# A change to a kernel

A Trainium2 kernel in Tile. Each change is traced through the code before it is run; then its result is given, and at the end why.

## The inputs

From the reference program:

~~~python
D_MODEL = 1024
BATCH = 1
SEQ = 256
DEPTH = 2
MEM_LEN = 256
HEAD_DIM = 64
DIFF_HEADS = 4
DIFF_QK = 32
DIFF_V = 2 * DIFF_QK
MLA_HEADS = 4
MLA_Q_RANK = 256
MLA_KV_RANK = 128
MLA_NOPE = 64
MLA_ROPE = 32
MLA_V = 64
SWA_Q_HEADS = 8
SWA_KV_HEADS = 2
SWA_GROUP = SWA_Q_HEADS // SWA_KV_HEADS
SWA_WINDOW = 128
D_MIX = DIFF_HEADS * DIFF_V + MLA_HEADS * MLA_V + SWA_Q_HEADS * HEAD_DIM
IN_SIZES = [DIFF_HEADS * 2 * DIFF_QK, DIFF_HEADS * 2 * DIFF_QK, DIFF_HEADS * DIFF_V,
            MLA_Q_RANK, MLA_KV_RANK, MLA_ROPE,
            SWA_Q_HEADS * HEAD_DIM, SWA_KV_HEADS * HEAD_DIM, SWA_KV_HEADS * HEAD_DIM]
D_IN = sum(IN_SIZES)
IN_SPLITS = [int(v) for v in np.cumsum(IN_SIZES)[:-1]]
X_HEADS = 4
X_HEAD_DIM = D_MODEL // X_HEADS
D_FF = -(-8 * D_MODEL // (3 * 256)) * 256
N_ALIBI = DIFF_HEADS + SWA_Q_HEADS
QBLK = 128
ROPE_THETA = 10000.0
EPS = 1e-6
CTX_LEN = 256
GRID_W = 64
N_HEADS = 16
HEAD_DIM_2 = D_MODEL // N_HEADS
D_FF_2 = 2816
N_MIXERS = 2
def setup_inputs(seed=0):
    out = dict(first_inputs(seed))
    for name, value in second_inputs(seed + 1).items():
        if name != "x":
            out[name + "_2"] = value
    return out
def setup_inputs(seed=0):
    import zlib
    import numpy as np
    out = dict(_drawn_inputs(seed))
    spreads = {}
    factors = {'g_mix_post': 2.783,
     'diff_head_g': 3.191,
     'mla_q_norm_g': 8.0,
     'mla_kv_norm_g': 8.0,
     'g_x_pre': 3.321,
     'g_x_post': 3.268,
     'g_ffn_pre': 3.0,
     'g_ffn_post': 4.174,
     'ctx_2': 200.0,
     'ada_b_2': 3.881,
     'na_rpb_2': 64.0,
     'c_ctx_2': 8.0}
    for name, (base, spread) in spreads.items():
        noise = np.random.default_rng([zlib.crc32(name.encode()), seed]).standard_normal(out[name].shape)
        drawn = base * np.exp(spread * noise) if base else spread * noise
        out[name] = jnp.asarray(drawn.astype(out[name].dtype))
    for name, factor in factors.items():
        out[name] = (out[name] * factor).astype(out[name].dtype)
    return out
~~~

## The kernel

This version passes the check below. Parts that the changes do not touch are left out, as marked.

~~~python
import math
from contextlib import ExitStack, contextmanager
import numpy as np
import concourse.bass as bass
import concourse.tile as tile
from concourse import mybir
from concourse._compat import with_exitstack
F32 = mybir.dt.float32
F32R = mybir.dt.float32r
BF16 = mybir.dt.bfloat16
I32 = mybir.dt.int32
AF = mybir.ActivationFunctionType
# ... lines 13 to 16 left out
P = 128
D = 1024
S = 256
NT = S // P
KD = D // P
DFF = 2816
DEPTH = 2
EPS = 1e-6
BIG = 1e30
ALPHA = (2.0 * DEPTH) ** 0.25
UNIT = 1024
# ... lines 28 to 34 stand in the diff
C_ID = 0
C_INV = C_ID + 128
C_DSC = C_INV + 16
# ... lines 38 to 77 left out
    return a, b
def urgent(f):
    def g(self, *args, **kw):
# ... lines 81 to 86 stand in the diff
        self.z = [[alloc([P, 4, S], name, F32R) for _ in range((nk + 3) // 4)] for _ in range(2)]
    def tok(self, k, t):
        return [z[k // 4][:, k % 4, t * P:(t + 1) * P] for z in self.z]
    def all(self, k):
        return [z[k // 4][:, k % 4] for z in self.z]
    def group(self, g, n, t):
        i, o = divmod(g, 4)
        return [z[i][:, o:o + n, t * P:(t + 1) * P] for z in self.z]
class Net:
    def __init__(self, ctx, tc, a):
# ... lines 97 to 99 left out
        self.pw = pool("w", bufs=NW)
        self.pwh = pool("wh", bufs=NH)
        self.pr = pool("r", bufs=NR)
        self.pf = pool("f", bufs=NF)
        self.pt = pool("gt", bufs=NP)
# ... lines 105 to 108 left out
        self.pc = pool("c", bufs=1)
# ... lines 110 to 112 left out
        self.ca = self.pc.tile([P, C_A], F32, name="ca")
        self.id = self.pc.tile([P, P], F32, name="id")
        self.one = self.pc.tile([P, P], F32, name="one")
        nc.gpsimd.memset(self.one, 1.0)
        self.pw5 = self.pc.tile([P, 4], F32, name="pw5")
        nc.gpsimd.memset(self.pw5, -0.5)
        self.x = [self.pc.tile([P, D], F32, name=f"x{t}") for t in range(NT)]
        self.tasks = []
# ... lines 121 to 126 stand in the diff
        self.ftag = tag
        for _ in range(n):
            if self.tasks:
                f = self.tasks.pop(0)[1]
                f()
                if f.__name__ == "load":
                    self.tasks.pop(0)[1]()
    def flush(self, key, tag="ps"):
        while any(t[0] == key for t in self.tasks):
            self.fill(1, tag)
    def slip(self, n=1):
        for _ in range(n):
            if self.later:
                self.later.pop(0)[1]()
    def modulated(self, l, ch):
        while any(k <= (l, ch) for k, _ in self.later):
            self.slip()
    @contextmanager
    def in_order(self):
        ins = self.nc.cur_bb.bb.instructions
        n = len(ins)
        yield
        last = {}
# ... lines 150 to 166 stand in the diff
    def r(self, shape=(P, D), name="r", dt=F32):
        return self.pr.tile(list(shape), dt, tag="r", name=self.nm(name))
    def h(self, shape, name="h", dt=F32):
        return self.ph.tile(list(shape), dt, tag="h", name=self.nm(name))
    def f(self, shape, name="f", dt=F32):
        return self.pf.tile(list(shape), dt, tag="f", name=self.nm(name))
    def junk(self):
        return self.pj.tile([P, D], BF16, tag="junk", name=self.nm("junk"))
# ... lines 175 to 181 stand in the diff
        return self.pp[tag].tile([P, 512], F32, tag=tag, name=self.nm(name))
    def bcast_row(self, src, name="g"):
        t = self.pg.tile([P, D], F32, tag="g", name=self.nm(name))
# ... lines 185 to 191 stand in the diff
    def split_w(self, w, kt, ncols, gc=None, alloc=None):
# ... lines 193 to 199 stand in the diff
        if gc is None:
            self.behind(nc.scalar.copy(H[:, 0:n], w[:, 0:n]))
            self.behind(nc.vector.tensor_tensor(out=L[:, 0:n], in0=w[:, 0:n], in1=H[:, 0:n], op=ALU.subtract))
        else:
            for k in range(kt):
                sl = slice(k * ncols, (k + 1) * ncols)
                g = self.gcol[:, gc + k:gc + k + 1]
                nc.scalar.activation(out=H[:, sl], in_=w[:, sl], func=AF.Copy, scale=g)
                nc.vector.scalar_tensor_tensor(out=L[:, sl], in0=w[:, sl], scalar=g, in1=H[:, sl], op0=ALU.mult,
                                               op1=ALU.subtract)
        return [z[:, 0:n].rearrange("p (k f) -> p k f", k=kt) for z in (H, L)]
    def unit(self, src, kt, ncols, gc=None, alloc=None):
        return self.split_w(self.load_w(src, kt, ncols), kt, ncols, gc, alloc)
    def mm3(self, out, lhs, rhs, start, stop):
        nc = self.nc
        nc.tensor.matmul(out, lhsT=lhs[0], rhs=rhs[0], start=start, stop=False)
        nc.tensor.matmul(out, lhsT=lhs[0], rhs=rhs[1], start=False, stop=False)
        nc.tensor.matmul(out, lhsT=lhs[1], rhs=rhs[0], start=False, stop=stop)
# ... lines 218 to 221 left out
    def to_hT(self, src, hT, t, mod=None, halves=(0, 1)):
        nc = self.nc
        for g in [4 * c for c in halves]:
            b = self.ps("tr", "pa")
            for k in range(4):
                nc.tensor.transpose(b[:, k * P:(k + 1) * P], src[:, (g + k) * P:(g + k + 1) * P], self.id)
            bv = b.rearrange("p (k q) -> p k q", k=4)
            if mod is not None:
                m = self.h([P, 4, P], "mod")
                for k in range(4):
                    A, B = mod[0][:, g + k:g + k + 1], mod[1][:, g + k:g + k + 1]
                    if g == 0:
                        nc.vector.tensor_scalar(out=m[:, k], in0=bv[:, k], scalar1=A, scalar2=B, op0=ALU.mult,
                                                op1=ALU.add)
                    else:
                        nc.scalar.activation(out=m[:, k], in_=bv[:, k], func=AF.Identity, scale=A, bias=B)
                bv = m
            self.hl(hT.group(g, 4, t), bv)
    def xstat(self, banks, lhs, src, c0, ncols, K, toks=(0, 1), last=0, lo=None, gc=None, nxt=None):
# ... lines 241 to 243 left out
        def part(i, g, u, cs=None):
            for k in range(g[1]):
                kk = g[0] + k
                for c in cs or range(nb):
                    cw = min(512, ncols - c * 512)
                    o = lo[i] if lo else 0
                    self.mm3(banks[i][c][:, o:o + cw], lhs(kk, toks[i]), [z[:, k, c * 512:c * 512 + cw] for z in u],
                             kk == 0, kk == K - 1)
        load = lambda g, alloc=None: self.unit(src[g[0] * P:(g[0] + g[1]) * P, c0:c0 + ncols], g[1], ncols,
                                               None if gc is None else gc + g[0], alloc)
        n = max(0, len(groups) - last)
        for g in groups[:n]:
            u = load(g)
            for i in range(len(toks)):
                part(i, g, u)
        held = [(g, load(g, self.hold(i))) for i, g in enumerate(groups[n:])]
        if nxt:
            self.nxt = nxt()
        for i in range(len(toks)):
# ... lines 263 to 270 stand in the diff
                for k0 in range(0, KD, kp)]
    def wstat(self, rhs, units, j, out):
        ks = [(k0 + k, u, k) for k0, kt, u in units for k in range(kt)]
        for i, (kk, u, k) in enumerate(ks):
            self.mm3(out, [z[:, k, j * P:(j + 1) * P] for z in u], rhs(kk), i == 0, i == len(ks) - 1)
    def rstd(self, ms, n, mult=None, add=None):
        nc = self.nc
        r = self.s(n, "rstd")
        m = self.s(n, "mse")
        if mult is not None:
            nc.gpsimd.tensor_scalar(out=m, in0=ms, scalar1=mult, scalar2=EPS, op0=ALU.mult, op1=ALU.add)
        elif add is not None:
            nc.gpsimd.tensor_scalar(out=m, in0=ms, scalar1=add, scalar2=EPS, op0=ALU.add, op1=ALU.add)
        else:
            nc.gpsimd.tensor_scalar(out=m, in0=ms, scalar1=EPS, scalar2=None, op0=ALU.add)
# ... lines 286 to 296 stand in the diff
        return self.rstd(ms, NT)
    def row_of(self, cols, r=None):
        nc = self.nc
        b = self.ps("row", "pa")
        for t in range(NT):
            d = self.h([P, P], "diag")
            nc.vector.tensor_scalar(out=d, in0=self.id, scalar1=cols[:, t:t + 1], scalar2=None, op0=ALU.mult)
# ... lines 304 to 308 left out
    def rms_post(self, banks, g):
        nc = self.nc
        for t in range(NT):
            ms = self.s(2, "ms")
            for c in range(2):
                sl = slice(c * 512, (c + 1) * 512)
                nc.scalar.activation(out=self.junk()[:, sl], in_=banks[t][c], func=AF.Square,
                                     scale=1.0 / 32, accum_out=ms[:, c:c + 1])
                nc.vector.tensor_tensor(out=banks[t][c], in0=banks[t][c], in1=g[:, sl], op=ALU.mult)
            r = self.rstd(ms[:, 0:1], 1, add=ms[:, 1:2])
            for c in range(2):
                sl = slice(c * 512, (c + 1) * 512)
                nc.vector.scalar_tensor_tensor(out=self.x[t][:, sl], in0=banks[t][c], scalar=r, in1=self.x[t][:, sl],
                                               op0=ALU.mult, op1=ALU.add)
    def proj_out(self, lhs, src, K, last=LAST, nxt=None):
        banks = [[self.ps("acc") for _ in range(2)] for _ in range(NT)]
        self.xstat(banks, lhs, src, 0, D, K, (0, 1), last, nxt=nxt)
        return banks
    def gate_unit(self, w_in, c, k0, gc=None):
        w = self.pw.tile([P, UNIT], F32, tag="w", name=self.nm("w"))
        wv = w.rearrange("p (k g f) -> p k g f", k=2, g=2)
        for i in range(2):
            self.nc.sync.dma_start(out=wv[:, :, i],
                                   in_=w_in[k0 * P:(k0 + 2) * P, i * DFF + c * 256:i * DFF + c * 256 + 256]
                                   .rearrange("(k p) f -> p k f", p=P))
        return self.split_w(w, 2, 512, None if gc is None else gc + k0)
    def gate_up(self, hT, w_in, c, rs=None, gc=None, tag="pf", first=None, mid=None):
        nc = self.nc
        bs = [self.ps("gu", tag) for _ in range(NT)]
        def part(k0, u, t):
            for k in range(2):
                self.mm3(bs[t], hT.tok(k0 + k, t), [z[:, k] for z in u], k0 + k == 0, k0 + k == KD - 1)
        if first:
            for t in range(NT):
                for i, u in enumerate(first):
                    part(2 * i, u, t)
        for k0 in range(2 * len(first or ()), KD, 2):
            u = self.gate_unit(w_in, c, k0, gc)
            for t in range(NT):
# ... lines 348 to 374 stand in the diff
            for c in cs:
                self.mm3(acc[t][c], [z[:, k % 2, t * P:(t + 1) * P] for z in gT],
                         [z[:, 0, c * 512:(c + 1) * 512] for z in u], k == 0, k == DFF // P - 1)
# ... lines 378 to 424 stand in the diff
        self.sin = self.pc.tile([P, NT, 16], F32, name="sin")
        ang = self.s(32, "ang")
        n = self.s(32, "angn")
        for t in range(NT):
            nc.vector.tensor_scalar(out=ang[:, t * 16:(t + 1) * 16], in0=self.ca[:, C_INV:C_INV + 16],
                                    scalar1=pf[:, t:t + 1], scalar2=None, op0=ALU.mult)
        magic = 12582912.0
        nc.vector.tensor_scalar(out=n, in0=ang, scalar1=1.0 / (2 * math.pi), scalar2=magic, op0=ALU.mult, op1=ALU.add)
        nc.vector.tensor_scalar(out=n, in0=n, scalar1=magic, scalar2=None, op0=ALU.subtract)
# ... lines 434 to 436 left out
        for c in (p1, p2, p3):
            nc.vector.scalar_tensor_tensor(out=ang, in0=n, scalar=-c, in1=ang, op0=ALU.mult, op1=ALU.add)
        pi = float(np.nextafter(np.float32(math.pi), np.float32(0)))
        nc.vector.tensor_scalar(out=ang, in0=ang, scalar1=pi, scalar2=-pi, op0=ALU.min, op1=ALU.max)
        nc.scalar.activation(out=self.sin.rearrange("p t f -> p (t f)"), in_=ang, func=AF.Sin)
# ... lines 442 to 448 stand in the diff
        nc.sync.dma_start(out=pr, in_=a["positions"].broadcast_to([P, S]))
        mask = self.h([P, NT, S], "swam")
        nc.sync.dma_start(out=mask, in_=a["const_b"][:, 0:512].rearrange("p (t s) -> p t s", t=NT))
        di = self.h([P, NT, S], "disti", I32)
        for t in range(NT):
            nc.gpsimd.tensor_tensor(out=di[:, t], in0=pr, in1=self.posc[:, t:t + 1].broadcast_to([P, S]), op=ALU.subtract)
        nc.scalar.activation(out=self.dist[:, 0], in_=di, func=AF.Abs)
        nc.gpsimd.tensor_tensor(out=self.dist[:, 1], in0=self.dist[:, 0], in1=mask, op=ALU.add)
    def exp_t(self, out, in_, mn, acc):
# ... lines 458 to 460 left out
        b = self.ps("tr", "pa")
# ... lines 462 to 474 left out
    def pair(self, src, dst, pr, ts=(0, 1)):
        nc = self.nc
        b = self.ps("tr", "pa")
# ... lines 478 to 481 left out
        sl = slice(ts[0] * P, (ts[-1] + 1) * P)
# ... lines 483 to 496 left out
    def l1(self, shape, name):
        return self.pl.tile(list(shape), F32, tag=name, name=self.nm(name))
    def mix(self, l):
        nc, a = self.nc, self.a
# ... lines 501 to 512 stand in the diff
        nc.sync.dma_start(out=gm[:, 384:448], in_=a["diff_head_g"][l:l + 1].broadcast_to([P, 64]))
        lp = self.h([P, 4, 32], "lp")
# ... lines 515 to 519 left out
        bv = [self.ps("val") for _ in range(NT)]
        for k0 in range(0, KD, 2):
# ... lines 522 to 558 left out
            tr = self.ps("tr", "pa")
# ... lines 560 to 591 left out
        mv = self.l1([P, NT, 256], "mv")
# ... lines 593 to 624 left out
                tr = self.ps("tr", "pa")
# ... lines 626 to 660 left out
            b = self.ps("ms", "pf")
# ... lines 662 to 762 left out
        def turn(key):
            pts = []
            for p in st[key]:
                pt = self.h([P, 512], "pt")
                self.transpose_p(p, pt)
                pts.append(pt)
            st[key] = pts
# ... lines 770 to 782 left out
        banks = self.proj_out(mT.tok, a["w_out"][l], KD)
# ... lines 784 to 818 left out
        ts = [("mem0", start)]
# ... lines 820 to 825 left out
        w_in, w_out = a["ffn_w_in_2"][0, 0], a["ffn_w_out_2"][0, 0]
        def load():
            self.craw = [self.f([P, D], "ctx") for _ in range(NT)]
            for t in range(NT):
                nc.sync.dma_start(out=self.craw[t], in_=a["ctx_2"][0, t * P:(t + 1) * P, :])
# ... lines 831 to 837 left out
        def up(c):
            self.cgT = self.gate_T(self.gate_up(self.cT, w_in, c, tag=self.ftag))
# ... lines 840 to 862 left out
        ts = [("ctx", start)]
# ... lines 864 to 868 left out
        hT = HT(self, "hT")
        rs = self.rms_pre(self.x, hT)
# ... lines 871 to 928 left out
        banks = self.proj_out(oT.tok, a["w_xo"][l], KD)
# ... lines 930 to 933 left out
        hT = HT(self, "hT")
        r = self.rms_pre(self.x, hT)
        rs = self.s(NT, "rh"), self.s(NT, "rr")
# ... lines 937 to 939 left out
        banks = self.ffn(hT, a["w_ffn_in"][l], a["w_ffn_out"][l], rs, 48 + 8 * l)
# ... lines 941 to 947 left out
        b = self.ps("tr", "pa")
# ... lines 949 to 954 left out
        b = self.ps("tr", "pa")
# ... lines 956 to 961 left out
        b = self.ps("tr", "pa")
# ... lines 963 to 971 left out
    def ada_bias(self, l):
        nc, a = self.nc, self.a
        r = self.ha([72, P], "adab")
        nc.sync.dma_start(out=r, in_=a["ada_b_2"][l].rearrange("(k p) -> k p", p=P))
        b = self.ps("tr", "pa")
        nc.tensor.transpose(b[:, 0:72], r, self.id[0:72, 0:72])
        for v in range(2):
            nc.vector.tensor_copy(self.mcol[l][:, v], b[:, 0:72])
    def ada_parts(self, l, ch):
        nc, a = self.nc, self.a
        vs = (0, 1) if l == 0 and ch < 10 else (0,)
        acc = []
        def part(u):
            if u == 0:
                acc.extend(self.ha([P, 512], "adam") for _ in vs)
            w = self.load_w(a["ada_w_2"][l][u * 256:(u + 1) * 256, ch * 512:(ch + 1) * 512], 2, 512, "wa")
            for i in range(2):
                k = 2 * u + i
                wk = w[:, i * 512:(i + 1) * 512]
                for v in vs:
                    sc = self.sc[:, k, v:v + 1]
                    if k == 0:
                        nc.vector.tensor_scalar(out=acc[v], in0=wk, scalar1=sc, scalar2=None, op0=ALU.mult)
                    else:
                        nc.vector.scalar_tensor_tensor(out=acc[v], in0=wk, scalar=sc, in1=acc[v], op0=ALU.mult,
                                                       op1=ALU.add)
            if u == 3:
                acc.append(self.par.tile([P, 32], F32, tag="adar", name=self.nm("adar")))
                for v in vs:
                    t = self.ha([P, 512], "adat")
                    nc.vector.transpose(out=t, in_=acc[v])
                    nc.vector.tensor_reduce(out=acc[-1][:, v * 16:(v + 1) * 16],
                                            in_=t.rearrange("p (b j) -> p b j", j=32), axis=AX.X, op=ALU.add)
# ... lines 1005 to 1017 left out
        b = self.ps("tr", "pa")
# ... lines 1019 to 1026 left out
    def ada_tasks(self):
        for l in range(DEPTH):
            ts = [((l, 0), lambda l=l: self.ada_bias(l))]
# ... lines 1030 to 1037 left out
    def gate(self, l, k0):
        src = self.gate_d[l][k0:k0 + 8].rearrange("k p -> (k p)").unsqueeze(0)
        return self.bcast_row(src, name="gate")
    def mod_first(self, l, v):
        A = self.s(8, "A")
        self.nc.gpsimd.tensor_scalar(out=A, in0=self.mcol[l][:, v, 8:16], scalar1=1.0, scalar2=None, op0=ALU.add)
        return A, self.mcol[l][:, v, 0:8]
    def mod_ln(self, ln_l, ln_i, l, m, v):
        nc = self.nc
        o = (ln_l * 3 + ln_i) * 8
        g, bb = self.cols[:, o:o + 8], self.cols[:, 48 + o:56 + o]
        sh, sc = self.mcol[l][:, v, m * 8:m * 8 + 8], self.mcol[l][:, v, m * 8 + 8:m * 8 + 16]
        s1, A, B = self.s(8, "s1"), self.s(8, "A"), self.s(8, "B")
        nc.gpsimd.tensor_scalar(out=s1, in0=sc, scalar1=1.0, scalar2=None, op0=ALU.add)
        nc.gpsimd.tensor_tensor(out=A, in0=s1, in1=g, op=ALU.mult)
        nc.gpsimd.tensor_tensor(out=B, in0=s1, in1=bb, op=ALU.mult)
# ... lines 1054 to 1068 stand in the diff
            z, mv = zs[t], mvs[t]
            nc.vector.tensor_scalar(out=z[:, 0:512], in0=z[:, 0:512], scalar1=mv[:, 0:1], scalar2=r, op0=ALU.subtract,
# ... lines 1071 to 1077 stand in the diff
                nc.vector.scalar_tensor_tensor(out=z[:, sl], in0=x[t][:, sl], scalar=ALPHA, in1=z[:, sl], op0=ALU.mult,
# ... lines 1079 to 1145 stand in the diff
        sm = self.s(12, "sm")
        for c in range(2):
            self.ln_z(z, sm, c, banks[c], x, gate)
        self.ln_norm(z, sm, hT, tt, mod)
        return z
    @urgent
    def ln_z(self, z, sm, c, bank, x, gate):
        nc = self.nc
        sl = slice(c * 512, (c + 1) * 512)
# ... lines 1155 to 1159 left out
    def ln_norm(self, z, sm, hT, tt, mod):
        nc = self.nc
        mv = self.s(2, "mv")
# ... lines 1163 to 1167 left out
    def na_bias_setup(self):
        nc, a = self.nc, self.a
        self.rpb_d = self.pd.tile([16, 64, 465], F32, name="rpbd")
        src = a["na_rpb_2"][0].rearrange("h y x -> h (y x)")
        nc.sync.dma_start(out=self.rpb_d, in_=src.unsqueeze(1).broadcast_to([16, 64, 465]))
        self.nb = [self.pblk.tile([P, 896], F32, name=f"nb{i}") for i in range(2)]
        for b in self.nb:
            nc.gpsimd.memset(b[:, 0:256], 0.0)
            nc.gpsimd.memset(b[:, 640:896], 0.0)
# ... lines 1177 to 1188 left out
    def na_ctx(self, hc, gq, tag="ps"):
        nc = self.nc
        W = self.a["na_w_qkv_2"][0]
# ... lines 1192 to 1211 left out
    def na(self, hc, hT, nxt):
        nc, a = self.nc, self.a
        W = a["na_w_qkv_2"][0]
# ... lines 1215 to 1262 left out
        def turn(gq, j, t):
            pts = []
            for p in state["p", gq, j, t]:
                b = self.ps("tr", "pa")
                for kk in range(4):
                    nc.tensor.transpose(b[:, kk * P:(kk + 1) * P], p[:, kk * P:(kk + 1) * P], self.id)
                pt = self.h([P, 512], "pt")
                nc.scalar.copy(pt, b)
                pts.append(pt)
            state["p", gq, j, t] = pts
# ... lines 1273 to 1290 left out
        def load(c, pr, alloc=None):
            return self.unit(WO[2 * pr * P:(2 * pr + 2) * P, c * 512:(c + 1) * 512], 2, 512, None, alloc)
# ... lines 1293 to 1314 left out
        for n, it in enumerate(items):
            if n + 1 < len(items):
# ... lines 1317 to 1322 stand in the diff
            turn(*it)
        mix(*items[-1])
        self.extra = 3
        us = [load(1, pr, self.hold(pr)) for pr in range(3)]
        us += [load(c, 3) for c in range(2)]
        self.nxt = nxt()
        for t in range(NT):
# ... lines 1330 to 1332 left out
            for c in range(2):
                product(c, 3, us[3 + c], t)
# ... lines 1335 to 1337 left out
    def conv(self, hT, nxt):
        nc, a = self.nc, self.a
        first, self.nxt = self.nxt, None
# ... lines 1341 to 1346 stand in the diff
                self.wstat(hT.all, us, 0, b[:, 0:S])
                bs.append(b)
            first = None
            u = self.hb([P, 2, S], "u")
            nc.scalar.copy(u[:, 0], bs[0][:, 0:S])
            nc.vector.tensor_tensor(out=u[:, 0], in0=u[:, 0], in1=bs[1][:, 0:S], op=ALU.mult)
            nc.vector.tensor_scalar(out=u[:, 1], in0=u[:, 0], scalar1=cw(1, k), scalar2=None, op0=ALU.mult)
            nc.vector.scalar_tensor_tensor(out=u[:, 1, 1:S], in0=u[:, 0, 0:S - 1], scalar=cw(0, k), in1=u[:, 1, 1:S],
                                           op0=ALU.mult, op1=ALU.add)
            nc.vector.scalar_tensor_tensor(out=u[:, 1, 0:S - 1], in0=u[:, 0, 1:S], scalar=cw(2, k),
                                           in1=u[:, 1, 0:S - 1], op0=ALU.mult, op1=ALU.add)
            nc.vector.tensor_tensor(out=u[:, 1], in0=u[:, 1], in1=bs[2][:, 0:S], op=ALU.mult)
            self.hl(zT.all(k), u[:, 1])
        return self.proj_out(zT.tok, a["sc_w_out_2"][0], KD, nxt=nxt)
    def block2(self, out):
        nc, a = self.nc, self.a
# ... lines 1363 to 1378 stand in the diff
            self.nk, self.nv = {}, {}
            self.nku = {0: self.wunits(W, D, 256)}
            self.nvu = {0: self.wunits(W, 2 * D, 256)}
        hT = HT(self, "h0")
        mx = self.mod_first(0, 0)
        for t in range(NT):
            self.to_hT(self.x[t], hT, t, mx)
        mod = self.mod_ln(0, 0, 0, 3, 0)
        self.extra = 1
        banks = self.ffn(hT, w_in[0, 0], w_out[0, 0], nxt=ahead(0, 0, (0, 16), na_first))
# ... lines 1389 to 1404 stand in the diff
        banks = self.ffn(hT, w_in[1, 1], w_out[1, 1], nxt=ahead(1, 2, (1, 64), lambda: None))
        update(banks, res=out)
@with_exitstack
def network(ctx: ExitStack, tc: tile.TileContext, a, out, stop=None, tap=None):
    net = Net(ctx, tc, a)
    with (tc.tile_pool(name="blk1", bufs=1) as net.pblk, tc.tile_pool(name="wa", bufs=NA) as net.pwa,
          tc.tile_pool(name="ha", bufs=4) as net.pha, tc.tile_pool(name="adar", bufs=3) as net.par,
          tc.tile_pool(name="l1", bufs=1) as net.pl, tc.tile_pool(name="g1", bufs=2) as net.pg):
        net.mem_tasks()
        net.ctx_tasks()
        for l in range(DEPTH):
            net.mix(l)
            if stop == f"mix{l}":
                return tap(net)
            net.cross(l)
            if stop == f"cross{l}":
                return tap(net)
# ... lines 1422 to 1431 stand in the diff
        "mla_w_q_up", "mla_kv_norm_g", "mla_w_kv_up", "swa_sinks", "w_out", "g_x_pre", "g_x_mem", "g_x_post", "w_xq",
        "w_xkv", "w_xo", "g_ffn_pre", "g_ffn_post", "w_ffn_in", "w_ffn_out", "c_2", "ctx_2", "c_ctx_2", "ada_w_2",
        "ada_b_2", "ln_g_2", "ln_b_2", "ffn_w_in_2", "ffn_w_out_2", "na_w_qkv_2", "na_w_out_2", "na_rpb_2",
        "sc_w_in_2", "sc_conv_2", "sc_w_out_2"]
# ... lines 1436 to 1450 left out
~~~

## The check

Each version is built for the chip and then run in the instruction-level simulator with its race detector on. The run must end, and the outputs must be finite and agree with the reference within bounds. A version can fail by a data race, a semaphore race, a deadlock, NaN or inf, wrong values, a read of memory that it has not written, or a refusal by the build. The simulator fills memory that was never written with NaN and refuses most reads of bytes that still belong to an earlier tile. Tile gives a tile its slot at its first write; tiles of one tag take their slots in the order in which the code first writes them, while other ready work may be reordered; a deadlock over slots is found when the kernel is built.

## Change 1, to the kernel above

~~~diff
--- before.py
+++ after.py
@@ -28,7 +28,8 @@
 NW, NA, NH, NR, NHB, NHC, NG, NF, NP, LAST = 3, 2, 5, 10, 8, 4, 3, 6, 2, 3
 URGENT = 30
 XO = "pa"
-EVERY = 1.75
+EVERY = 3.8
+SLIP, SLIPN = 3, 4
 SLOPES = [float(np.float32(2.0 ** (-8.0 * i / 12))) for i in range(1, 13)]
 SWA_SL = SLOPES[:8]
 DIFF_SL = SLOPES[8:]
@@ -81,6 +82,7 @@
         with self.tc.high_priority(URGENT):
             return f(self, *args, **kw)
     return g
+NOSYNC = mybir.DependencyInfo(mybir.DependencyClass.NoSync, mybir.DependencyReason.DATA)
 class HT:
     def __init__(self, net, name, nk=KD, alloc=None):
         alloc = alloc or net.r
@@ -121,6 +123,8 @@
         self.later = []
         self.units = 0
         self.extra = 0
+        self.pe = None
+        self.rows = None
         self.nxt = None
         self.last = {}
     def fill(self, n=1, tag="ps"):
@@ -150,17 +154,13 @@
         for i in ins[n:]:
             if i.engine in (mybir.EngineType.DVE, mybir.EngineType.Activation, mybir.EngineType.Pool):
                 if i.engine in last:
-                    self.tc.add_manual_dep(i, last[i.engine],
-                                           mybir.DependencyInfo(mybir.DependencyClass.NoSync,
-                                                                mybir.DependencyReason.DATA), reason="in order")
+                    self.tc.add_manual_dep(i, last[i.engine], NOSYNC, reason="in order")
                 last[i.engine] = i.name
         self.last = last
     def behind(self, i):
         i = i.ins
         if i.engine in self.last:
-            self.tc.add_manual_dep(i, self.last[i.engine],
-                                   mybir.DependencyInfo(mybir.DependencyClass.NoSync, mybir.DependencyReason.DATA),
-                                   reason="in order")
+            self.tc.add_manual_dep(i, self.last[i.engine], NOSYNC, reason="in order")
     def nm(self, s):
         self.n += 1
         return f"{s}_{self.n}"
@@ -175,7 +175,8 @@
     def hb(self, shape, name="hb", dt=F32):
         return self.phb.tile(list(shape), dt, tag="hb", name=self.nm(name))
     def ha(self, shape, name="ha"):
-        return self.pha.tile(list(shape), F32, tag="ha", name=self.nm(name))
+        pool, tag = (self.pe, "wh" if name == "adam" else "wl") if self.pe else (self.pha, "ha")
+        return pool.tile(list(shape), F32, tag=tag, name=self.nm(name))
     def s(self, n, name="s", dt=F32):
         return self.ps_.tile([P, n], dt, tag="s", name=self.nm(name))
     def ps(self, name="ps", tag="ps"):
@@ -185,7 +186,8 @@
         self.tc.keep_in_program_order(self.nc.sync.dma_start(out=t, in_=src.broadcast_to([P, D])))
         return t
     def load_w(self, src, kt, ncols, tag="w"):
-        w = (self.pw if tag == "w" else self.pwa).tile([P, UNIT], F32, tag=tag, name=self.nm(tag))
+        pool, tag = (self.pw, tag) if tag == "w" else (self.pz, "z") if self.pe else (self.pwa, tag)
+        w = pool.tile([P, UNIT], F32, tag=tag, name=self.nm("w"))
         v = w[:, 0:kt * ncols].rearrange("p (k f) -> p k f", k=kt)
         self.nc.sync.dma_start(out=v, in_=src.rearrange("(k p) f -> p k f", p=P))
         return w
@@ -193,7 +195,7 @@
         nc = self.nc
         n = kt * ncols
         self.units += 1
-        if int(self.units / EVERY) > int((self.units - 1) / EVERY):
+        if self.pe is None and int(self.units / EVERY) > int((self.units - 1) / EVERY):
             self.slip()
         H, L = [alloc([P, UNIT], n, F32R) if alloc else self.pwh.tile([P, UNIT], F32R, tag=n, name=self.nm(n))
                 for n in ("wh", "wl")]
@@ -263,8 +265,14 @@
             for c in range(nb):
                 for g, u in held:
                     part(i, g, u, (c,))
+    def row_loads(self):
+        if self.rows:
+            self.rows()
+            self.rows = None
     def hold(self, i):
-        return self.f if i < self.extra else None
+        return self.f if i < self.extra else self.e if self.pe and i == self.extra else None
+    def e(self, shape, name, dt):
+        return self.pe.tile(list(shape), dt, tag=name, name=self.nm(name))
     def wunits(self, src, c0, ncols, gc=None):
         kp = UNIT // ncols
         return [(k0, kp, self.unit(src[k0 * P:(k0 + kp) * P, c0:c0 + ncols], kp, ncols, None if gc is None else gc + k0))
@@ -286,11 +294,12 @@
         nc.gpsimd.tensor_tensor(out=r, in0=m, in1=self.pw5[:, 0:1].broadcast_to([P, n]), op=ALU.pow)
         return r
     def rms_pre(self, src, hT):
+        for t in range(NT):
+            self.to_hT(src[t], hT, t)
+        return self.rms_of(src)
+    def rms_of(self, src):
         nc = self.nc
         ms = self.s(NT, "ms")
-        for t in range(NT):
-            for c in range(2):
-                self.to_hT(src[t], hT, t, halves=(c,))
         for t in range(NT):
             self.tc.keep_in_program_order(nc.scalar.activation(out=self.junk(), in_=src[t], func=AF.Square,
                                                                scale=1.0 / 32, accum_out=ms[:, t:t + 1]))
@@ -348,27 +357,26 @@
                 part(k0, u, t)
             if mid and k0 == 2:
                 mid()
-        sils = []
-        for t in range(NT):
-            gate, up = bs[t][:, 0:256], bs[t][:, 256:512]
-            sil = self.hb([P, 256], "sil")
-            nc.scalar.activation(out=sil, in_=gate, func=AF.Tanh, scale=0.5 if rs is None else rs[0][:, t:t + 1])
-            nc.vector.scalar_tensor_tensor(out=sil, in0=sil, scalar=1.0, in1=gate, op0=ALU.add, op1=ALU.mult)
-            nc.vector.scalar_tensor_tensor(out=sil, in0=sil, scalar=0.5 if rs is None else rs[1][:, t:t + 1], in1=up,
-                                           op0=ALU.mult, op1=ALU.mult)
-            sils.append(sil)
-        return sils
-    def gate_T(self, sils):
-        nc = self.nc
-        gT = [self.pt.tile([P, 2, S], F32R, tag=f"gt{i}", name=self.nm("gT")) for i in range(2)]
-        for t, sil in enumerate(sils):
+        return [self.silu(bs[t], t, rs) for t in range(NT)]
+    def silu(self, b, t, rs):
+        nc = self.nc
+        gate, up = b[:, 0:256], b[:, 256:512]
+        sil = self.hb([P, 256], "sil")
+        nc.scalar.activation(out=sil, in_=gate, func=AF.Tanh, scale=0.5 if rs is None else rs[0][:, t:t + 1])
+        nc.vector.scalar_tensor_tensor(out=sil, in0=sil, scalar=1.0, in1=gate, op0=ALU.add, op1=ALU.mult)
+        nc.vector.scalar_tensor_tensor(out=sil, in0=sil, scalar=0.5 if rs is None else rs[1][:, t:t + 1], in1=up,
+                                       op0=ALU.mult, op1=ALU.mult)
+        return sil
+    def gate_T(self, sils, gT=None, ts=(0, 1)):
+        nc = self.nc
+        gT = gT or [self.pt.tile([P, 2, S], F32R, tag=f"gt{i}", name=self.nm("gT")) for i in range(2)]
+        for t in ts:
             b = self.ps("tr", "pa")
             for k in range(2):
-                nc.tensor.transpose(b[:, k * P:(k + 1) * P], sil[:, k * P:(k + 1) * P], self.id)
+                nc.tensor.transpose(b[:, k * P:(k + 1) * P], sils[t][:, k * P:(k + 1) * P], self.id)
             self.hl([z[:, :, t * P:(t + 1) * P] for z in gT], b[:, 0:256].rearrange("p (k q) -> p k q", k=2))
         return gT
-    def ffn(self, hT, w_in, w_out, rs=None, gc=None, nxt=None):
-        nc = self.nc
+    def ffn(self, hT, w_in, w_out, rs=None, gc=None, nxt=None, late=False):
         n = DFF // 256
         acc = [[self.ps("acc") for _ in range(2)] for _ in range(NT)]
         def out_part(gT, k, u, t, cs=(0, 1)):
@@ -378,47 +386,88 @@
         load = lambda k, alloc=None: self.unit(w_out[k * P:(k + 1) * P, :], 1, D, None, alloc)
         first, self.nxt = self.nxt, None
         gT = [None] * n
-        for c in range(n):
+        for c in range(n - 1):
             def transposed(c, sils):
                 gT[c] = self.gate_T(sils)
+            if c == n // 2:
+                self.row_loads()
+            if self.pe and c < n - 2:
+                self.slip(SLIP)
             mid = (lambda s=sils: transposed(0, s)) if c == 1 else None
             sils = self.gate_up(hT, w_in, c, rs, gc, first=first if c == 0 else None, mid=mid)
-            if 0 < c < n - 1:
+            if c > 0:
                 for k in (2 * c - 2, 2 * c - 1):
                     u = load(k)
                     for t in range(NT):
                         out_part(gT[c - 1], k, u, t)
                     if k % 2 == 0:
                         transposed(c, sils)
-        us = [load(k, self.hold(k - 2 * n + 4)) for k in range(2 * n - 4, 2 * n)]
+        bs = [self.ps("gu", "pf") for _ in range(NT)]
+        gus, us = [], []
+        def up(i, t):
+            for k in range(2):
+                self.mm3(bs[t], hT.tok(2 * i + k, t), [z[:, k] for z in gus[i]], i + k == 0, 2 * i + k == KD - 1)
+        def out(j, t, cs=(0, 1)):
+            for c in cs:
+                for k in (2 * j, 2 * j + 1):
+                    out_part(gT[n - 2 + j], 2 * n - 4 + k, us[k], t, (c,))
+        m = 2 if late else 4
+        for i in range(4):
+            gus.append(self.gate_unit(w_in, n - 1, 2 * i, gc))
+            up(i, 0)
+            if not late:
+                up(i, 1)
+        for i in range(m if late else 0):
+            up(i, 1)
+        us += [load(2 * n - 4 + k, self.hold(k)) for k in range(2)]
+        sils = [self.silu(bs[0], 0, rs)]
+        out(0, 0, (0,))
+        gT[n - 1] = self.gate_T(sils, ts=(0,))
+        out(0, 0, (1,))
+        us += [load(2 * n - 4 + k, self.hold(k)) for k in range(2, 4)]
         if nxt:
             self.nxt = nxt()
-        for t in range(NT):
-            for ks in ((0, 1), (2, 3)) if t == 0 else ((0, 1, 2, 3),):
-                if ks[0] == 2:
-                    transposed(n - 1, sils)
-                for h in range(2):
-                    for k in ks:
-                        out_part(gT[n - 2 + k // 2], 2 * n - 4 + k, us[k], t, (h,))
+        if not late:
+            sils.append(self.silu(bs[1], 1, rs))
+            self.gate_T(sils, gT[n - 1], (1,))
+            out(1, 0)
+            for c in range(2):
+                for j in range(2):
+                    out(j, 1, (c,))
+            return acc
+        out(1, 0)
+        for i in range(m, 4):
+            up(i, 1)
+        sils.append(self.silu(bs[1], 1, rs))
+        out(0, 1, (0,))
+        self.gate_T(sils, gT[n - 1], (1,))
+        out(0, 1, (1,))
+        out(1, 1)
         return acc
     def setup1(self):
         nc, a = self.nc, self.a
         load = [lambda t=t: nc.sync.dma_start(out=self.x[t], in_=a["x"][0, t * P:(t + 1) * P, :]) for t in range(NT)]
         load[0]()
         nc.scalar.dma_start(out=self.id, in_=a["const_a"][:, C_ID:C_ID + P])
+        r = self.h([16, P], "grows")
+        nc.scalar.dma_start(out=r, in_=a["g_mix_pre"].rearrange("l (k p) -> (l k) p", p=P))
         load[1]()
         self.gcol = self.pc.tile([P, 64], F32, name="gcol")
-        r = self.h([16, P], "grows")
-        nc.scalar.dma_start(out=r, in_=a["g_mix_pre"].rearrange("l (k p) -> (l k) p", p=P))
         self.posc = pc = self.s(2, "posc", I32)
         nc.scalar.dma_start(out=pc, in_=a["positions"].rearrange("o (t p) -> p (o t)", p=P))
         nc.scalar.dma_start(out=self.ca[:, P:C_A], in_=a["const_a"][:, P:C_A])
         self.dist = self.pblk.tile([P, 2, NT, S], F32, name="dist")
         hT = HT(self, "hT")
-        r1 = self.rms_pre(self.x, hT)
-        b = self.ps("tr", "pa")
-        nc.tensor.transpose(b[:, 0:16], r, self.id[0:16, 0:16])
-        nc.vector.tensor_copy(self.gcol[:, 0:16], b[:, 0:16])
+        for t in range(NT):
+            self.to_hT(self.x[t], hT, t)
+            if t == 0:
+                b = self.ps("tr")
+                self.tc.keep_in_program_order(nc.tensor.transpose(b[:, 0:16], r, self.id[0:16, 0:16]))
+                nc.vector.tensor_copy(self.gcol[:, 0:16], b[:, 0:16])
+        return hT
+    def angles(self):
+        nc = self.nc
+        pc = self.posc
         pf = self.s(2, "posf")
         nc.vector.tensor_copy(pf, pc)
         self.cos = self.pc.tile([P, NT, 16], F32, name="cos")
@@ -442,7 +491,6 @@
         nc.vector.scalar_tensor_tensor(out=n, in0=ang, scalar=-1.0, in1=ang, op0=ALU.mult, op1=ALU.max)
         nc.vector.tensor_scalar(out=n, in0=n, scalar1=-1.0, scalar2=math.pi / 2, op0=ALU.mult, op1=ALU.add)
         nc.scalar.activation(out=self.cos.rearrange("p t f -> p (t f)"), in_=n, func=AF.Sin)
-        return hT, r1
     def distances(self):
         nc, a = self.nc, self.a
         pr = self.h([P, S], "posr", I32)
@@ -501,12 +549,15 @@
         W = a["w_in"][l]
         gc = 8 * l
         if l == 0:
-            hT, r1 = self.setup1()
+            hT = self.setup1()
         else:
             hT = HT(self, "hT")
             r1 = self.rms_pre(self.x, hT)
         bm = [[self.ps("mla")] for _ in range(NT)]
         self.xstat(bm, hT.tok, W, 768, 416, KD, gc=gc)
+        if l == 0:
+            r1 = self.rms_of(self.x)
+            self.angles()
         gm = self.l1([P, 448], "gm")
         nc.sync.dma_start(out=gm[:, 0:256], in_=a["mla_q_norm_g"][l:l + 1].broadcast_to([P, 256]))
         nc.sync.dma_start(out=gm[:, 256:384], in_=a["mla_kv_norm_g"][l:l + 1].broadcast_to([P, 128]))
@@ -1054,15 +1105,17 @@
         nc.gpsimd.tensor_tensor(out=B, in0=B, in1=sh, op=ALU.add)
         return A, B
     @urgent
-    def ln_update(self, banks, x, gate, hT=None, mod=None):
+    def ln_update(self, banks, x, gate, g, bb, hT=None, mod=None, order=None, out=None):
         nc = self.nc
         zs = [self.pz.tile([P, D], F32, tag="z", name=self.nm("z")) for _ in range(NT)]
         sms = [self.s(12, "sm") for _ in range(NT)]
         mvs = [self.s(4, "mv") for _ in range(NT)]
+        half = lambda c: slice(c * 512, (c + 1) * 512)
         def stat(t):
-            mv = mvs[t]
+            mv, r = mvs[t], self.s(1, "rstd")
             nc.vector.bn_aggr(mv[:, 0:2], sms[t])
-            r = self.rstd(mv[:, 1:2], 1)
+            nc.vector.tensor_scalar(out=mv[:, 3:4], in0=mv[:, 1:2], scalar1=EPS, scalar2=None, op0=ALU.add)
+            nc.gpsimd.tensor_tensor(out=r, in0=mv[:, 3:4], in1=self.pw5[:, 0:1], op=ALU.pow)
             nc.gpsimd.tensor_scalar(out=mv[:, 2:3], in0=mv[:, 0:1], scalar1=r, scalar2=-1.0, op0=ALU.mult, op1=ALU.mult)
             return r
         def norm(t, r):
@@ -1071,7 +1124,7 @@
                                     op1=ALU.mult)
             nc.scalar.activation(out=z[:, 512:1024], in_=z[:, 512:1024], func=AF.Identity, scale=r, bias=mv[:, 2:3])
         def part(t, c, i):
-            z, sl = zs[t], slice(c * 512, (c + 1) * 512)
+            z, sl = zs[t], half(c)
             if i == 0:
                 nc.vector.tensor_tensor(out=z[:, sl], in0=banks[t][c], in1=gate[:, sl], op=ALU.mult)
             elif i == 1:
@@ -1079,67 +1132,101 @@
                                                op1=ALU.add)
             else:
                 nc.vector.bn_stats(sms[t][:, c * 6:(c + 1) * 6], z[:, sl])
-        def steps(t):
+        def turn(t):
             bs = []
-            ms = [self.h([P, 4, P], "mod") for _ in range(2)]
             for c in range(2):
-                b = self.ps("tr", "pa")
-                for k in range(4):
-                    kk = 4 * c + k
-                    nc.tensor.transpose(b[:, k * P:(k + 1) * P], zs[t][:, kk * P:(kk + 1) * P], self.id)
-                bs.append(b.rearrange("p (k q) -> p k q", k=4))
-            hs = [hT.group(4 * c, 4, t) for c in range(2)]
-            A = lambda k: mod[0][:, k:k + 1]
-            B = lambda k: mod[1][:, k:k + 1]
-            for k in range(4):
-                nc.vector.tensor_scalar(out=ms[0][:, k], in0=bs[0][:, k], scalar1=A(k), scalar2=B(k), op0=ALU.mult,
+                for i in range(2):
+                    b = self.ps("tr", "ps" if c else "pa")
+                    for k in range(2):
+                        kk = 4 * c + 2 * i + k
+                        nc.tensor.transpose(b[:, k * P:(k + 1) * P], zs[t][:, kk * P:(kk + 1) * P], self.id)
+                    bs.append(b[:, 0:2 * P].rearrange("p (k q) -> p k q", k=2))
+            return bs
+        def modulate(t, bs, c):
+            m = self.h([P, 4, P], "mod")
+            for k in range(2):
+                kk = 4 * c + k
+                A, B = [[mod[i][:, kk + j:kk + j + 1] for j in (0, 2)] for i in range(2)]
+                nc.vector.tensor_scalar(out=m[:, k], in0=bs[2 * c][:, k], scalar1=A[0], scalar2=B[0], op0=ALU.mult,
                                         op1=ALU.add)
-                nc.scalar.activation(out=ms[1][:, k], in_=bs[1][:, k], func=AF.Identity, scale=A(4 + k), bias=B(4 + k))
-                yield
-            for c in range(2):
-                nc.scalar.copy(hs[c][0], ms[c])
-            yield
-            for c in range(2):
-                nc.vector.tensor_tensor(out=hs[c][1], in0=ms[c], in1=hs[c][0], op=ALU.subtract)
-                yield
+                nc.scalar.activation(out=m[:, 2 + k], in_=bs[2 * c + 1][:, k], func=AF.Identity, scale=A[1], bias=B[1])
+            nc.scalar.copy(hT.group(4 * c, 4, t)[0], m)
+            return m
+        def rest(t, m, c, e=None):
+            H, L = hT.group(4 * c, 4, t)
+            (e or nc.vector).tensor_tensor(out=L, in0=m, in1=H, op=ALU.subtract)
         with self.in_order():
             for c in range(2):
                 for i in range(3):
                     part(0, c, i)
             r = stat(0)
             if hT is None:
-                norm(0, r)
+                def centred(t, c):
+                    nc.vector.scalar_tensor_tensor(out=zs[t][:, half(c)], in0=zs[t][:, half(c)], scalar=mvs[t][:, 0:1],
+                                                   in1=g[:, half(c)], op0=ALU.subtract, op1=ALU.mult)
+                def scaled(t, c, r):
+                    nc.vector.scalar_tensor_tensor(out=x[t][:, half(c)], in0=zs[t][:, half(c)], scalar=r,
+                                                   in1=bb[:, half(c)], op0=ALU.mult, op1=ALU.add)
+                def store(t, c, e):
+                    e.dma_start(out=out[0, t * P:(t + 1) * P, half(c)], in_=x[t][:, half(c)])
+                for i in range(3):
+                    part(1, 0, i)
+                zh, xh = [[v[0][:, half(c)] for c in range(2)] for v in (zs, x)]
                 for c in range(2):
-                    for i in range(3):
-                        part(1, c, i)
+                    nc.scalar.activation(out=zh[c], in_=zh[c], func=AF.Identity, scale=r, bias=mvs[0][:, 2:3])
+                nc.gpsimd.tensor_tensor(out=zh[0], in0=zh[0], in1=g[:, half(0)], op=ALU.mult)
+                nc.gpsimd.tensor_tensor(out=xh[0], in0=zh[0], in1=bb[:, half(0)], op=ALU.add)
+                store(0, 0, nc.sync)
+                nc.gpsimd.tensor_tensor(out=zh[1], in0=zh[1], in1=g[:, half(1)], op=ALU.mult)
+                for i in range(3):
+                    part(1, 1, i)
+                r1 = stat(1)
+                for c in range(2):
+                    centred(1, c)
+                nc.vector.tensor_tensor(out=xh[1], in0=zh[1], in1=bb[:, half(1)], op=ALU.add)
+                store(0, 1, nc.scalar)
+                for c in range(2):
+                    scaled(1, c, r1)
+                    store(1, c, nc.scalar if c else nc.sync)
+                return
+            if order != "late":
+                part(1, 0, 0)
+            norm(0, r)
+            bs = turn(0)
+            if order == "both":
+                part(1, 0, 1)
+                part(1, 0, 2)
+                for i in range(3):
+                    part(1, 1, i)
+                r = stat(1)
+                ms = [modulate(0, bs, 0)]
+                norm(1, r)
+                ms.append(modulate(0, bs, 1))
+                rest(0, ms[0], 0)
+                rest(0, ms[1], 1, nc.gpsimd)
+            else:
+                ms = [modulate(0, bs, c) for c in range(2)]
+                rest(0, ms[0], 0)
+                if order == "late":
+                    part(1, 0, 0)
+                rest(0, ms[1], 1, nc.gpsimd)
+                part(1, 0, 1)
+                part(1, 0, 2)
+                for i in range(3):
+                    part(1, 1, i)
                 norm(1, stat(1))
-                return zs
-            part(1, 0, 0)
-            norm(0, r)
-            part(1, 0, 1)
-            s = steps(0)
-            for o in ((1, 0, 2), None, None, (1, 1, 0), None, (1, 1, 1), None, (1, 1, 2), None):
-                if o:
-                    part(*o)
-                else:
-                    next(s, None)
-            r = stat(1)
-            for _ in s:
-                pass
-            norm(1, r)
-            for _ in steps(1):
-                pass
+            bs = turn(1)
+            ms = [modulate(1, bs, c) for c in range(2)]
+            for c in range(2):
+                rest(1, ms[c], c)
         return zs
-    def ln_keep(self, zs, x, g, bb, out=None):
-        nc = self.nc
-        e = nc.gpsimd if out is None else nc.vector
+    def ln_keep(self, zs, x, g, bb):
+        nc = self.nc
         for t in range(NT):
             for c in range(2):
                 sl = slice(c * 512, (c + 1) * 512)
-                self.behind(e.tensor_tensor(out=zs[t][:, sl], in0=zs[t][:, sl], in1=g[:, sl], op=ALU.mult))
-                e.tensor_tensor(out=x[t][:, sl], in0=zs[t][:, sl], in1=bb[:, sl], op=ALU.add)
-                if out is not None:
-                    nc.sync.dma_start(out=out[0, t * P:(t + 1) * P, sl], in_=x[t][:, sl])
+                self.behind(nc.gpsimd.tensor_tensor(out=zs[t][:, sl], in0=zs[t][:, sl], in1=g[:, sl], op=ALU.mult))
+                nc.gpsimd.tensor_tensor(out=x[t][:, sl], in0=zs[t][:, sl], in1=bb[:, sl], op=ALU.add)
     @urgent
     def ln_chain(self, banks, x, gate, hT, tt, mod):
         z = self.r(name="z")
@@ -1317,6 +1404,10 @@
                 scores(*items[n + 1])
             if n:
                 mix(*items[n - 1])
+            if n == 8:
+                self.row_loads()
+            if n < 14:
+                self.slip(SLIPN)
             if n < len(slices):
                 for f in slices[n]:
                     f()
@@ -1341,6 +1432,8 @@
         zT = HT(self, "zT")
         cw = lambda w, k: self.cols[:, 96 + w * 8 + k:97 + w * 8 + k]
         for k in range(KD):
+            if k == KD // 2:
+                self.row_loads()
             bs = []
             for us in first or self.conv_units(k):
                 b = self.ps("cv")
@@ -1363,16 +1456,17 @@
         w_in, w_out = a["ffn_w_in_2"], a["ffn_w_out_2"]
         rows = []
         def ahead(l, i, gate, first):
-            def f():
+            def load():
                 rows[:] = [self.gate(*gate), self.bcast_row(a["ln_g_2"][l, i:i + 1]),
                            self.bcast_row(a["ln_b_2"][l, i:i + 1])]
-                return first()
-            return f
+            self.rows = load
+            return first
         first = lambda l, i: lambda: [self.gate_unit(w_in[l, i], 0, k) for k in range(0, KD, 2)]
-        def update(banks, name=None, mod=None, res=None):
+        def update(banks, name=None, mod=None, order=None, res=None):
             hT = HT(self, name) if name else None
-            zs = self.ln_update(banks, self.x, rows[0], hT, mod)
-            self.ln_keep(zs, self.x, rows[1], rows[2], res)
+            zs = self.ln_update(banks, self.x, *rows, hT, mod, order, res)
+            if name:
+                self.ln_keep(zs, self.x, *rows[1:])
             return hT
         def na_first():
             W = a["na_w_qkv_2"][0]
@@ -1389,16 +1483,17 @@
         self.extra = 0
         self.na_ctx(self.hc, 0, "pf")
         self.na_val(self.hc, 0, 0, "pf")
-        hT = update(banks, "h1", mod)
+        hT = update(banks, "h1", mod, order="both")
         mod = self.mod_ln(0, 1, 0, 6, 0)
         banks = self.na(self.hc, hT, ahead(0, 1, (0, 40), first(0, 1)))
         hT = update(banks, "h2", mod)
+        self.modulated(1, 18)
         mod = self.mod_ln(0, 2, 1, 0, 0)
-        banks = self.ffn(hT, w_in[0, 1], w_out[0, 1], nxt=ahead(0, 2, (0, 64), first(1, 0)))
-        hT = update(banks, "h3", mod)
+        banks = self.ffn(hT, w_in[0, 1], w_out[0, 1], nxt=ahead(0, 2, (0, 64), first(1, 0)), late=True)
+        hT = update(banks, "h3", mod, order="late")
         mod = self.mod_ln(1, 0, 1, 3, 0)
         banks = self.ffn(hT, w_in[1, 0], w_out[1, 0], nxt=ahead(1, 0, (1, 16), lambda: self.conv_units(0)))
-        hT = update(banks, "h4", mod)
+        hT = update(banks, "h4", mod, order="both")
         mod = self.mod_ln(1, 1, 1, 6, 0)
         banks = self.conv(hT, ahead(1, 1, (1, 40), first(1, 1)))
         hT = update(banks, "h5", mod)
@@ -1422,10 +1517,11 @@
             net.ffn1(l)
             if stop == f"ffn{l}":
                 return tap(net)
-        net.modulated(1, 18)
+        net.modulated(0, 18)
         net.flush("ctx", "pf")
     with tc.tile_pool(name="blk2", bufs=1) as net.pblk, tc.tile_pool(name="nq", bufs=2) as net.pq, \
-            tc.tile_pool(name="g", bufs=NG) as net.pg, tc.tile_pool(name="z", bufs=2) as net.pz:
+            tc.tile_pool(name="g", bufs=NG) as net.pg, tc.tile_pool(name="z", bufs=2) as net.pz, \
+            tc.tile_pool(name="e", bufs=1) as net.pe, tc.tile_pool(name="adar2", bufs=3) as net.par:
         net.na_bias_setup()
         net.block2(out)
 _INS = ["x", "mem", "positions", "g_mix_pre", "g_mix_post", "w_in", "diff_lambda", "diff_head_g", "mla_q_norm_g",
~~~

### Trace

1. Hunks in diff order.
   - Constants: `EVERY` becomes 3.8; `SLIP, SLIPN = 3, 4` is new.
   - `NOSYNC` names a dependency that was written out before.
   - `self.pe` and `self.rows` start as None.
   - `ha` and `load_w` change pool once `self.pe` is set: `ha` to tags "wh"/"wl" of `pe`, the ada weights to tag "z" of `pz`.
   - `split_w` slips only while `self.pe is None`.
   - `row_loads`, `e`: new. `hold` may return `self.e`, also tags "wh"/"wl" of `pe`.
   - `rms_pre` is split; `silu` takes one token tile, and `gate_T` can be limited to one by `ts`.
   - `ffn`: chunk 10 is separate, with an optional late order; slips for c = 0..8.
   - `setup1`, `angles`, `mix`: a new order.
   - `ln_update`: four half-filled transpose banks in "pa" and "ps", three orders, a new final path with stores.
   - `na`, `conv`, `block2`: earlier row loads, slips, a `modulated` call.
   - `network`: `modulated(0, 18)`; pools `e` (bufs=1) and `adar2` (bufs=3).

2. Setup. Does gcol exist before use? `nc.vector.tensor_copy(self.gcol[:, 0:16], b[:, 0:16])` precedes `self.xstat(bm, ..., gc=gc)`. For l = 0, `r1` is assigned straight after `xstat`, and `x` is unchanged in between. `angles` reads `self.posc`, loaded in `setup1`. Closed.

3. The last ffn chunk. `up` uses start `i + k == 0`, true only for i = 0, k = 0, and stop `2 * i + k == KD - 1`, which is 7 at i = 3, k = 1. Each token has its own bank, so starting bs[1] later does not clear bs[0]'s bits (the Trainium skill's PSUM page: a first matmul clears one bank in the quadrants written). For acc, k = 18, 19 come from `out(0, ...)` and k = 20, 21 from `out(1, ...)`. In both orders `out(1, t)` comes last for each bank, so stop falls at k = 21. gT[10] for token 0 is written before `out(1, 0)`, and for token 1 before `out(1, 1)`. Closed.

4. Weight slots in the late order, NH = 5, extra 3. Even with extra 0, us[0] would take `e` and us[1] the fifth slot; us[2] and us[3] follow gus[0] and gus[1], whose last reads `up(0, 1)` and `up(1, 1)` are earlier. The `nxt()` units then wait for gus[2] and gus[3], released by `up(2, 1)` and `up(3, 1)`, and after that for us[1] and us[2]. Those matmuls need nothing from `nxt()`. With extra 3 there are more free slots. Closed.

5. `turn`. Banks are 2c+i with columns 4c+2i+k. `modulate` takes bank 2c for kk and bank 2c+1 for kk+2, writing m[:, k] and m[:, 2+k]: consistent. Vector and scalar read different banks. The "ps" banks need acc slots: `part(0, c, 0)`'s reads come before `turn(0)`, and `part(1, c, 0)`'s before `turn(1)`. The bank count per tag is left out, but the order gives no cycle. GpSimd's `rest` touches only SBUF. Closed.

6. Final update. Token 0 has z normalised on scalar, then multiplied by g and added to bb; token 1 has (z - mean)·g, then ·r + bb. `r` and `r1` are separate tiles. Each store follows the write of its half in code. Closed.

7. Row loads. `self.rows = load` is set when `ahead(...)` is evaluated as an argument, before the body runs. It is consumed at c = 5, n = 8 or k = 4, before the next `update`. The three "g" slots are free at the first row load and later are released by the previous `update`. Closed.

8. Pool `e`: one slot per tag. Can an "adam" tile and a held weight want "wh" in a crossing order? Part 0 creates it: `if u == 0: acc.extend(self.ha([P, 512], "adam") for _ in vs)`. Parts 1 and 2 accumulate, and part 3 reads it last by `nc.vector.transpose(out=t, in_=acc[v])`. For l = 1 there is a single v. So the slot is occupied from part 0's first write until part 3, wherever in the code part 3 is slipped.

9. Which part is open when the first ffn of block2 reaches its holds? There `self.extra = 1`, so `hold(0)` is `self.f` and `hold(1)` returns `self.e`. Slips before it: `if self.pe and c < n - 2: self.slip(SLIP)` with n = 11 runs for c = 0..8, so 9 × 3 = 27 tasks. At the end of block 1 `modulated(0, 18)` has emptied the l = 0 tasks. If block 1's own slips did not go past them, l = 1 begins with `ts = [((l, 0), lambda l=l: self.ada_bias(l))]`, leaving 26 tasks for channels. Lines 1030 to 1037, which build the rest, are left out.

10. Testing the plausible layouts, since `part(u)` runs for u = 0..3.
    - Four tasks per channel: 26 = 6·4 + 2, so channel 6 is after part 1, open.
    - Four parts and a finishing task: 26 = 5·5 + 1, so channel 5 is after part 0, open.
    - A finish delayed by one channel: 26 = 4 + 4·5 + 2, open again.

    The EVERY constant changes the start only if block 1 had gone into l = 1. That would additionally put a `pha` tile across the close of its pool.

11. Following an open adam. us[1]'s H asks for `pe` tag "wh" after adam's first write. The slot is freed only after part 3, which is slipped in `na`. Parts 1 to 3 need `load_w`, which now takes `(self.pz, "z")`. Those z tiles come after `ln_update`'s `zs` in code, and first writes within a tag keep code order. The first `zs` write reads `banks[t][c]`, whose accumulation includes us[1]. Thus us[1] waits for part 3, part 3 for a z tile, the z tile for `zs`, and `zs` for us[1]: a cycle. Nothing printed closes adam before the hold; `modulated(1, 18)` stands only after the na update.

12. Other uses of `e`. In `na`, extra = 3 and the holds are 0..2, all `self.f`. The second ffn and later ones come after `modulated(1, 18)`, so no adam is open. The short-lived "wl" tiles (`adat`, the bias rows) are released within their task. Closed.

13. Space: `e` adds 2 × 4 KiB plus a little; the total cannot be formed.

14. Weighing: arithmetic, PSUM flags and row order hold. The one crossing found is the single "wh" slot shared by a multi-task accumulator and us[1]. It depends on the left-out task list, but 27 slips leave the accumulator open in each natural layout. Forecast: a deadlock over slots when the kernel is built.

Verdict before the run: it deadlocks (chance of passing: 36 in 100).

### Result

The version deadlocked.

~~~text
DeadlockException: Deadlock detected!
Tile wh_2536_12607 (needed by I-12609, InstTensorCopy from kernel.py::203) is waiting for a slot of tag 'wh' of pool 'e' (bufs=1); all of that tag's slots are held by adam_2463_12242.
Tile wh_2558_12666 (needed by I-12668, InstTensorCopy from kernel.py::203) is waiting for a slot of tag 'wh' of pool 'wh' (bufs=5); all of that tag's slots are held by wh_2543_12636, wh_2546_12642, wh_2549_12648, wh_2552_12654, wh_2555_12660.
Tile w_2602_12989 (needed by I-12990, InstDMACopy from kernel.py::192) is waiting for a slot of tag 'w' of pool 'w' (bufs=3); all of that tag's slots are held by w_2535_12605, w_2557_12664, w_2599_12983.
If the tiles on a line above must be live at the same time, raise bufs= for their tag or give some of them another tag.
  line 1543, in kernel: with tile.TileContext(nc) as tc:
~~~

## Trying a fix

Step 11 found this fault: `adam_2463_12242` holds the one slot of tag 'wh' in pool 'e', and `wh_2536_12607` is the high half of `us[1]` in the first `ffn` of `block2`. Step 10's count of 26 = 4 + 4·5 + 2 fits the names: 2463 is followed by only two names, 2464 and 2465, before the next chunk. The lines on pools 'wh' and 'w' follow from that stall. One repair is to close the accumulator before `hold` hands out `self.e`.

~~~diff
--- before.py
+++ after.py
@@ -125,4 +125,5 @@
         self.extra = 0
         self.pe = None
+        self.summing = False
         self.rows = None
         self.nxt = None
@@ -271,5 +272,11 @@
             self.rows = None
     def hold(self, i):
-        return self.f if i < self.extra else self.e if self.pe and i == self.extra else None
+        if i < self.extra:
+            return self.f
+        if self.pe and i == self.extra:
+            while self.later and self.summing:
+                self.slip()
+            return self.e
+        return None
     def e(self, shape, name, dt):
         return self.pe.tile(list(shape), dt, tag=name, name=self.nm(name))
@@ -1034,4 +1041,5 @@
         acc = []
         def part(u):
+            self.summing = u < 3
             if u == 0:
                 acc.extend(self.ha([P, 512], "adam") for _ in vs)
~~~

`hold` now slips the remaining parts before `us[1]` takes pool 'e', so the last read of `adam` stands earlier in the code and needs nothing from `us[1]`. Their weights take "z" slots before `ln_update` asks for any. Pools keep their sizes. Risks are a left-out finishing task that keeps a `ha` tile across slips, and a later fault that this deadlock hid, in the new `ln_update` orders or row loads. Passing is more likely than not. Chance of passing: 70 in 100.

The patched version passed the check.

The run confirms that the build gets past the deadlock and the check passes; it was not run on a chip. The patch cures the fault, giving up the deferral of the open channel's remaining parts into `na`. Their number and the kind of name 2465, which the message does not print, depend on left-out lines. Because the guard stands in `hold`, every printed use of `self.e` is covered.

## Why change 1 failed

A tile that lives over several deferred tasks must be finished, in code order, before another tile first asks for its only slot, when its remaining tasks queue behind that other tile's readers. That first writes within a tag keep code order comes from the description of the check. Before the change the two never met: `ha` drew "adam" from `self.pha` under "ha", and `hold` returned None past `self.extra`, so such a weight took a slot of `pwh`.

On a chip. The build stops while the instructions are being ordered, so no program exists and nothing reaches a chip.

The trace in hindsight. The decisive steps were 8 to 11, and the counts of step 9 and, for its third layout, step 10 hold. Step 10 took its layouts from left-out lines; the message shows that an "adam" tile was open at a held weight but not its channel or part. That it was the first `ffn` of `block2` follows from the printed code, as in step 12. Step 11's z-tile link rests on the printed `load_w` and code order; the message does not list tag "z", so that link stays likely. The patched version issues the remaining parts before that held weight and passes, which agrees with it. Step 10's remark on a `pha` tile across the pool's close is not touched by either run.

To carry over. When an accumulator that lives over several deferred tasks shares a one-slot tag with another tile, check, wherever the task pump may have stopped, that its last read stands in the code before the other tile's first write, or that its remaining tasks need nothing that waits for the other tile.
